# A change to a kernel

A Trainium2 kernel in Tile. Each change is traced through the code before it is run; then its result is given, and at the end why.

## The inputs

From the reference program:

~~~python
D_MODEL = 2048
BATCH = 1
SEQ = 512
DEPTH = 2
GRID_W = 64
EPS = 1e-6
A_HEADS = 8
A_DK = 128
A_DV = 128
A_CHUNK = 64
CONV_W = 5
B_HEADS = 8
B_KV_HEADS = 2
B_HD = 128
Q_BLOCK = 128
ROPE_THETA = 10000.0
C_WIDTH = 2048
C_GROUPS = 16
C_CHUNK = 128
A_W = A_HEADS * A_DK
B_W = B_HEADS * B_HD
B_KV_W = B_KV_HEADS * B_HD
IN0_SIZES = (A_W, A_W, A_HEADS * A_DV, A_HEADS * A_DV, 4 * A_HEADS, B_W, B_KV_W, B_KV_W, B_W)
kernel_name = "hybrid_deltanet_gqa_gmlp_encoder"
_drawn_inputs = setup_inputs
def setup_inputs(seed: int = 0) -> dict:
    key = jax.random.key(seed)
    ks = jax.random.split(key, 20)
    ne = (DEPTH + 1) // 2
    no = DEPTH // 2
    f32 = jnp.float32
    def nrm(k, shape, scale):
        return jax.random.normal(k, shape, f32) * scale
    in0 = sum(IN0_SIZES)
    x = nrm(ks[0], (BATCH, SEQ, D_MODEL), 1.0)
    norm0_g = 1.0 + nrm(ks[1], (ne, D_MODEL), 0.02)
    w_in0 = nrm(ks[2], (ne, D_MODEL, in0), D_MODEL ** -0.5)
    conv0_w = nrm(ks[3], (ne, CONV_W, 3 * A_W), CONV_W ** -0.5)
    a_log0 = jnp.log(jax.random.uniform(ks[4], (ne, 2, A_HEADS), f32, 1.0, 16.0))
    dt = jnp.exp(jax.random.uniform(ks[5], (ne, 2, A_HEADS), f32, math.log(1e-3), math.log(1e-1)))
    dt_bias0 = dt + jnp.log(-jnp.expm1(-dt))
    a_onorm_g0 = 1.0 + nrm(ks[6], (ne, A_DV), 0.02)
    b_qnorm_g0 = 1.0 + nrm(ks[7], (ne, B_HD), 0.02)
    b_knorm_g0 = 1.0 + nrm(ks[8], (ne, B_HD), 0.02)
    w_out0 = nrm(ks[9], (ne, A_HEADS * A_DV + B_W, D_MODEL), (A_HEADS * A_DV + B_W) ** -0.5)
    norm1_g = 1.0 + nrm(ks[10], (no, D_MODEL), 0.02)
    w_in1 = nrm(ks[11], (no, D_MODEL, 3 * C_WIDTH), D_MODEL ** -0.5)
    c_ln_g1 = 1.0 + nrm(ks[12], (no, C_WIDTH), 0.02)
    c_ln_b1 = nrm(ks[13], (no, C_WIDTH), 0.02)
    c_ws1 = nrm(ks[14], (no, C_GROUPS, C_CHUNK, C_CHUNK), C_CHUNK ** -0.5)
    c_bs1 = 1.0 + nrm(ks[15], (no, C_GROUPS, C_CHUNK), 0.01)
    w_out1 = nrm(ks[16], (no, C_WIDTH, D_MODEL), C_WIDTH ** -0.5)
    return {"x": x, "norm0_g": norm0_g, "w_in0": w_in0, "conv0_w": conv0_w, "a_log0": a_log0,
            "dt_bias0": dt_bias0, "a_onorm_g0": a_onorm_g0, "b_qnorm_g0": b_qnorm_g0,
            "b_knorm_g0": b_knorm_g0, "w_out0": w_out0, "norm1_g": norm1_g, "w_in1": w_in1,
            "c_ln_g1": c_ln_g1, "c_ln_b1": c_ln_b1, "c_ws1": c_ws1, "c_bs1": c_bs1, "w_out1": w_out1}
def setup_inputs(seed=0):
    import zlib
    import numpy as np
    out = dict(_drawn_inputs(seed))
    spreads = {}
    factors = {'norm0_g': 3.696,
     'a_onorm_g0': 5.965,
     'b_qnorm_g0': 8.0,
     'b_knorm_g0': 8.0,
     'norm1_g': 3.789,
     'c_ln_g1': 8.0,
     'c_ln_b1': 8.0,
     'c_bs1': 8.0}
    for name, (base, spread) in spreads.items():
        noise = np.random.default_rng([zlib.crc32(name.encode()), seed]).standard_normal(out[name].shape)
        drawn = base * np.exp(spread * noise) if base else spread * noise
        out[name] = jnp.asarray(drawn.astype(out[name].dtype))
    for name, factor in factors.items():
        out[name] = (out[name] * factor).astype(out[name].dtype)
    return out
~~~

## The kernel

This version passes the check below. Parts that the changes do not touch are left out, as marked.

~~~python
from contextlib import ExitStack
import concourse.bass as bass
import concourse.tile as tile
from concourse import mybir
from concourse.masks import make_identity
from concourse._compat import with_exitstack
F32 = mybir.dt.float32
F32R = mybir.dt.float32r
AF = mybir.ActivationFunctionType
ALU = mybir.AluOpType
AX = mybir.AxisListType
P = 128
D = 2048
T = 512
NT = T // P
KT = D // P
H = 8
C = 64
NC = T // C
EPS = 1e-6
RSQ = 128.0 ** -0.5
@with_exitstack
def encoder(ctx: ExitStack, tc: tile.TileContext, x, norm0_g, w_in0, conv0_w, a_log0, dt_bias0,
# ... lines 24 to 29 left out
    sb = ctx.enter_context(tc.tile_pool(name="sb", bufs=1))
    ps = ctx.enter_context(tc.tile_pool(name="ps", bufs=1, space=bass.MemoryType.PSUM))
    dr = ctx.enter_context(tc.tile_pool(name="dr", bufs=1, space=bass.MemoryType.DRAM))
    n_ = [0]
    def uid(s):
        n_[0] += 1
        return f"{s}_{n_[0]}"
    def big(s, shape, dt=F32):
        return sb.tile(shape, dt, tag="big", bufs=8, name=uid(s))
    def m4(s, shape, dt=F32):
        return sb.tile(shape, dt, tag="m4", bufs=6, name=uid(s))
    def st(s, shape, dt=F32):
        return sb.tile(shape, dt, tag="st", bufs=12, name=uid(s))
    def tiny(s, shape):
        return sb.tile(shape, F32, tag="tiny", bufs=8, name=uid(s))
    def acc(s="acc"):
        return ps.tile([P, 512], F32, tag="acc", bufs=4, name=uid(s))
    def aux(s="aux"):
        return ps.tile([P, 512], F32, tag="aux", bufs=2, name=uid(s))
    def chain(s="chain"):
        return ps.tile([P, 512], F32, tag="chain", bufs=2, name=uid(s))
    def cst(s, shape, dt=F32):
        return sb.tile(shape, dt, tag=s, bufs=1, name=s)
    mm = nc.tensor.matmul
    ident = cst("ident", [P, P])
    make_identity(nc, ident)
    nhalf = cst("nhalf", [P, 16])
    nc.gpsimd.memset(nhalf, -0.5)
    ones = cst("ones", [P, P])
    nc.gpsimd.memset(ones, 1.0)
    def rsqrt(o, i):
        nc.gpsimd.tensor_tensor(o, i, nhalf[: i.shape[0], : i.shape[1]], op=ALU.pow)
    def transpose(o, i, k=P):
        nc.tensor.transpose(out=o, in_=i, identity=ident[:k, :k])
    al_d = dr.tile([3, 16, T], F32, name="al_d")
    kv_d = dr.tile([T, 2, 1024], F32, name="kv_d")
    g1_d = dr.tile([2, H, 4, C, C], F32, name="g1_d")
    g2_d = dr.tile([2, H, 4, C, C], F32, name="g2_d")
    u_d = dr.tile([P, 2, C * C], F32, name="u_d")
    e_d = dr.tile([3, P, 1024], F32, name="e_d")
    o_d = dr.tile([2, T, 1024], F32, name="o_d")
    ag_d = dr.tile([T, 1024], F32, name="ag_d")
    bg_d = dr.tile([H, P, T], F32, name="bg_d")
    bq_d = dr.tile([T, 1024], F32, name="bq_d")
    bk_d = dr.tile([T, 256], F32, name="bk_d")
    yb_d = dr.tile([H, P, T], F32, name="yb_d")
    x1_d = dr.tile([T, D], F32, name="x1_d")
    class Lane:
        def __init__(self, width):
            self.todo, self.credit, self.width = [], 0.0, width
        def add(self, gen, par=False):
            self.todo.append([gen, 0, par])
        def active(self):
            n = 1
            while n < min(self.width, len(self.todo)) and self.todo[n][2] and self.todo[n - 1][2]:
                n += 1
            return self.todo[:n]
        def busy(self):
            return any(z[1] <= 1 for z in self.active())
        def run(self, budget, w=1.0):
            for z in self.active():
                z[1] -= w
            self.credit = min(self.credit + budget, 1.0)
            while self.credit > 0:
                z = next((z for z in self.active() if z[1] < 0.35), None)
                if z is None:
                    self.credit = min(self.credit, 0.0)
                    return
                try:
                    c = next(z[0])
                except StopIteration:
                    self.todo.remove(z)
                    continue
                if c < 0:
                    z[1] = -c
                else:
                    self.credit -= c
        def drain(self):
            while self.todo:
                self.run(1.0)
    RATE = 0.42
    RATES = {'V0': 0.44, 'K1': 0.36, 'BG0': 0.44, 'BQ0': 0.46, 'A1': 0.4, 'Q1': 0.38, 'K0': 0.38}
    ST = [1, 4, 6, 9, 11, 14]
    front, back, side = Lane(2), Lane(4), Lane(1)
    done, pend = set(), []
    def spill(dst, src, wait=4, eng=None):
        pend.append([wait, dst, src, eng or nc.sync])
    def stored(key, wait=4):
        pend.append([wait, None, key, None])
    def tick(w=1.0):
        for z in pend:
            z[0] -= w
        while pend and pend[0][0] < 0.35:
            _, dst, src, eng = pend.pop(0)
            if dst is None:
                done.add(src)
            else:
                eng.dma_start(dst, src)
    def sub(w, dve):
        dve *= w
        tick(w)
        if front.busy() and back.busy():
            f = 0.75 if ("scan", 1) in done else 0.35 if len(front.todo) <= 4 else 0.45 if "W" in done else 0.55
            front.run(f * dve, w)
            back.run((1.0 - f) * dve, w)
        else:
            front.run(dve, w)
            back.run(dve, w)
        side.run(1.0, w)
    groups = []
    def group(name, w, c0, n, tr=False):
        groups.append((name, w, c0, n, tr))
    group("A2", wi0, 3776, 352)
    for nm, c0 in (("K0", 1024), ("K1", 1536), ("Q0", 0), ("Q1", 512)):
        group(nm, wi0, c0, 512, True)
    cols_of = {"V0": (2048, 512, True), "V1": (2560, 512, True), "A0": (3072, 352, False), "A1": (3424, 352, False),
               "BQ0": (4128, 512, False), "BQ1": (4640, 512, False), "BKV": (5152, 512, False)}
    ORD = "V0 BQ0 V1 BQ1 BKV A0 A1".split()
    for nm in ORD:
        group(nm, wi0, *cols_of[nm])
    for nm, c0 in (("BG0", 5664), ("BG1", 6176)):
        group(nm, wi0, c0, 512, True)
    for j in range(4):
        group(f"O{j}", wo0, j * 512, 512)
# ... lines 154 to 158 left out
    for j in range(4):
        group(f"R{j}", wo1, j * 512, 512)
    slabs = [(gi, q) for gi in range(len(groups)) for q in range(KT // 2)]
    raws, splits = {}, {}
    LOOK = 2
    def load_raw(qi):
        if qi >= len(slabs) or qi in raws:
            return
        gi, q = slabs[qi]
        _, w, c0, n, _ = groups[gi]
        raw = sb.tile([P, 2, 512], F32, tag="raw", bufs=3, name=uid("raw"))
        nc.sync.dma_start(raw[:, :, :n], w[q * 256:(q + 1) * 256, c0:c0 + n].rearrange("(a p) c -> p a c", p=P))
        raws[qi] = raw
    def split(i):
        if i >= 2 * len(slabs) or i in splits:
            return
        qi, a = divmod(i, 2)
        n = groups[slabs[qi][0]][3]
        raw = raws[qi]
        hi = sb.tile([P, 512], F32R, tag="whi", bufs=LOOK + 1, name=uid("whi"))
        lo = sb.tile([P, 512], F32R, tag="wlo", bufs=LOOK + 1, name=uid("wlo"))
# ... lines 180 to 186 left out
    def warm(func):
        nc.scalar.activation(wrm, nhalf[:, 0:1], func)
    def proj(name, act, evac, first=None, late=None, func=None, tail=None):
        i0 = pos[0]
        nm, _, _, n, tr = groups[i0 // KT]
        assert nm == name, (nm, name)
        banks = [acc() for _ in range(4)]
        half = chain() if tail is not None else None
        rate = RATES.get(name, RATE) if i0 < 14 * KT else 0.45
        def part(i, b):
            last = i == i0 + KT - 1
            if tail is None or b < 3:
                part_(i, b, banks[b], slice(0, n))
                if last:
                    evac(b, banks[b])
                return
            for c, bank in ((0, banks[3]), (256, half)):
                part_(i, b, bank, slice(c, c + 256))
                if last:
                    tail(b, bank[:, 0:256], c)
        def part_(i, b, bank, cs):
# ... lines 208 to 212 left out
            if tr:
                mm(pt, lhsT=hi[:, s], rhs=ah, start=f, stop=False)
                mm(pt, lhsT=hi[:, s], rhs=al, start=False, stop=False)
                mm(pt, lhsT=lo[:, s], rhs=ah, start=False, stop=l)
            else:
                mm(pt, lhsT=ah[:, s], rhs=hi[:, cs], start=f, stop=False)
                mm(pt, lhsT=ah[:, s], rhs=lo[:, cs], start=False, stop=False)
                mm(pt, lhsT=al[:, s], rhs=hi[:, cs], start=False, stop=l)
        tl = LOOK + 1 if tail is not None else 0
        for i in range(i0, i0 + KT - tl):
            for z in range(LOOK + 1 if i else 1):
                split(i + z)
            if late is not None and i == i0 + 10:
# ... lines 226 to 228 left out
            for b in range(4):
                if first is not None and (b == 2 or i == 0 and b == 1):
                    next(first, None)
                part(i, b)
                sub(n / 512, rate)
# ... lines 234 to 241 left out
        pos[0] = i0 + KT
    hT_h = [big("hTh", [P, 8, T], F32R) for _ in range(2)]
    hT_l = [big("hTl", [P, 8, T], F32R) for _ in range(2)]
    xts = [big("xt", [P, 2, D]) for _ in range(2)]
    rows = st("rows", [P, P])
    cvr = st("cvr", [P, P])
    def load_x(c0, n):
        for i in range(2):
            nc.sync.dma_start(xts[i][:, :, c0:c0 + n],
                              x2[i * 256:(i + 1) * 256, c0:c0 + n].rearrange("(t p) c -> p t c", p=P))
    for qi in range(2):
        raws[qi] = sb.tile([P, 2, 512], F32, tag="raw", bufs=3, name=uid("raw"))
    def load_half(k):
        _, w, c0, n, _ = groups[0]
        nc.scalar.dma_start(raws[k // 2][:, k % 2, :n], w[k * P:(k + 1) * P, c0:c0 + n])
# ... lines 257 to 276 left out
    def x_turn(k):
        pt = chain("xk") if k % 2 else aux("xk")
        for t in range(NT):
            transpose(pt[:, t * P:(t + 1) * P], xts[t // 2][:, t % 2, k * P:(k + 1) * P])
        g = gcol[:, k:k + 1]
        hi = hT_h[k // 8][:, k % 8, :]
        nc.scalar.activation(hi, pt, AF.Copy, scale=g)
        nc.vector.scalar_tensor_tensor(hT_l[k // 8][:, k % 8, :], pt, g, hi.bitcast(F32), ALU.mult, ALU.subtract)
    def x_sq(q, t):
        jk = m4("jk", [P, 512])
        nc.scalar.activation(jk, xts[t // 2][:, t % 2, q * 512:(q + 1) * 512], AF.Square, accum_out=ssx[:, t, q:q + 1])
    def busy_pe(n):
        pt = aux("idle")
        for _ in range(n):
            mm(pt[:, 0:P], lhsT=ones, rhs=ones, start=True, stop=True)
    AHEAD = 2
    busy_pe(5)
# ... lines 294 to 321 left out
    def norm_row():
        dg = st("dg0", [P, NT, P])
        for t in range(NT):
            nc.vector.tensor_scalar(dg[:, t, :], ident, rs0[:, t:t + 1], None, ALU.mult)
        yield -3
        pt = aux()
        for t in range(NT):
            mm(pt[:, t * P:(t + 1) * P], lhsT=ones, rhs=dg[:, t, :], start=True, stop=True)
        nc.scalar.copy(rs0B, pt)
        yield 0.5
    def act_in(hs, ls):
        def f(k):
            return hs[k // 8][:, k % 8, :], ls[k // 8][:, k % 8, :]
        return f
    act0 = act_in(hT_h, hT_l)
    al_ps = []
    def evac_ag(c0, n):
        def f(t, pt):
            na = min(n, 1024 - c0)
            s = st("ag", [P, 352])
            nc.scalar.activation(s[:, :na], pt[:, :na], AF.Silu, scale=rs0[:, t:t + 1])
            spill(ag_d[t * P:(t + 1) * P, c0:c0 + na], s[:, :na])
            if n > na:
                if not al_ps:
                    al_ps.append(st("al", [P, NT, 64]))
                    nc.gpsimd.memset(al_ps[0], 0.0)
                nc.vector.tensor_scalar(al_ps[0][:, t, :].rearrange("p (g z) -> p g z", g=2)[:, :, 0:16],
                                        pt[:, na:na + 32].rearrange("p (g z) -> p g z", g=2), rs0[:, t:t + 1], None,
                                        ALU.mult)
# ... lines 351 to 353 left out
    sstat = cst("sstat", [P, H, NT])
    def conv_silu(kind, blk, s, dst):
        v = st("cv", [P, T])
        tp = lambda j: taps[:, j * 24 + blk:j * 24 + blk + 1]
        nc.scalar.activation(v, s, AF.Copy, scale=tp(2))
        yield -1
# ... lines 360 to 365 left out
        if kind == "v":
            nc.scalar.activation(dst, v, AF.Silu)
        else:
            nc.scalar.activation(dst, v.rearrange("p (c e i) -> p c e i", e=2, i=C), AF.Silu)
    def sumsq(src, h, z):
        nc.scalar.activation(z.rearrange("p (c e i) -> p c e i", e=2, i=C), src, AF.Square)
        yield -3
        pt = aux("ssq")
        for t in range(NT):
            transpose(pt[:, t * P:(t + 1) * P], z[:, t * P:(t + 1) * P])
        nc.vector.tensor_reduce(sstat[:, h, :], pt.rearrange("p (t d) -> p t d", t=NT), AX.X, ALU.add)
        yield 0.6
    def spill_nat(src4, j, h):
        yield -3
        pt = aux()
        for t in range(NT):
            transpose(pt[:, t * P:(t + 1) * P], src4(t))
        s = st("nat", [P, NT, P])
        nc.scalar.copy(s, pt.rearrange("p (t d) -> p t d", t=NT))
        yield -5
        nc.sync.dma_start(kv_d[:, j, h * P:(h + 1) * P].rearrange("(t p) d -> p t d", p=P), s)
    def force(key):
        n = 0
        while key not in done:
            n += 1
            assert n < 3000, key
            tick()
            front.run(1.0)
            back.run(1.0)
            side.run(1.0)
    def until(*keys):
        while not all(k in done for k in keys):
            yield -1
    def conv_gen(kind, g, b, s):
        h = g * 4 + b
        yield from conv_gen_(kind, g, b, s)
        done.add((kind, h))
    def conv_gen_(kind, g, b, s):
        h = g * 4 + b
        if kind == "v":
            yield from conv_silu("v", 16 + h, s, s)
            yield from spill_nat(lambda t: s[:, t * P:(t + 1) * P], 1, h)
            return
        kv = kqT[g][:, b].rearrange("p (c e) i -> p c e i", e=4)
        dst = kv[:, :, 1:3, :] if kind == "k" else kv[:, :, 0::3, :]
        yield from conv_silu(kind, (8 if kind == "k" else 0) + h, s, dst)
        if kind == "q":
            yield from sumsq(dst, h, s)
        else:
            flat = kqT[g][:, b].rearrange("p c i -> p (c i)")
            yield from spill_nat(lambda t: flat[:, t * 256 + 64:t * 256 + 192], 0, h)
    def evac_conv(kind, g):
        def f(b, pt):
            s = st("cs", [P, T])
            nc.vector.tensor_mul(s, pt, rs0B)
            front.add(conv_gen(kind, g, b, s), True)
        return f
    def evac_bg(g):
        def f(b, pt):
            s = st("bg", [P, T])
            nc.vector.tensor_mul(s, pt, rs0B)
            spill(bg_d[g * 4 + b], s)
        return f
    def kq_chunk(h, c):
        return kqT[h // 4][:, h % 4, 2 * c:2 * c + 2, :].rearrange("p a i -> p (a i)")
    c1S = cst("c1S", [P, NC, H])
    c2S = cst("c2S", [P, NC, H])
    c3S = cst("c3S", [P, NC, H])
    rkS = cst("rkS", [P, NC, H])
    glB = cst("glB", [P, P])
    def batch():
# ... lines 437 to 446 left out
        pt = aux()
# ... lines 448 to 464 left out
        for d in range(2):
            for e in range(2):
                q = d * 64 + e * 32
                src = al_d[:, d * 8:d * 8 + 8, :].rearrange("j h (c f) -> j h c f", f=P)[:, :, :, e * C:(e + 1) * C]
                nc.sync.dma_start(axb[q:q + 32], src.rearrange("j h c f -> (h c) j f"))
        delta, beta, rk = (bsA[:, i, :] for i in range(3))
        rowM, colM = (bsA[:, i, :] for i in range(4, 6))
# ... lines 472 to 504 left out
        pg = aux()
        mm(pg[:, 0:P], lhsT=ones, rhs=dg, start=True, stop=True)
        nc.vector.tensor_copy(glB, pg[:, 0:P])
        yield 2.0
        B = 32
# ... lines 510 to 512 left out
        for z, (r0, k0) in enumerate(blks):
            dq = m4("dq", sh)
            row, col = (lambda t, r0=r0: t[:, r0:r0 + B].unsqueeze(2).to_broadcast(sh)), \
                (lambda t, k0=k0: t[:, k0:k0 + B].unsqueeze(1).to_broadcast(sh))
            nc.vector.tensor_tensor(dq, row(delta), col(delta), op=ALU.subtract)
            if z < 2:
                nc.gpsimd.affine_select(out=dq, in_=dq, pattern=[[1, B], [-1, B]], compare_op=ALU.is_ge,
                                        fill=-1e30, base=0, channel_multiplier=0)
            dqs.append((dq, row, col))
            yield 1.15
        yield -6
# ... lines 524 to 526 left out
        M = big("M", [P, 4, B, B])
# ... lines 528 to 542 left out
        nc.vector.tensor_copy(rowM[b], rk[b])
        nc.vector.tensor_copy(colM[f], rk[f])
        nc.vector.tensor_mul(colM[b], beta[b], rk[b])
        yield 0.8
        for z in range(3):
            dq, row, col = dqs[z]
            for y in (dq, row(rowM), col(colM)):
                nc.vector.tensor_tensor(M[:, z], M[:, z], y, op=ALU.mult)
                yield 1.15
        W = big("W", [P, 4, B, B])
        nc.gpsimd.memset(W[:, 0:2], 0.0)
        nc.gpsimd.affine_select(out=W[:, 0:2], in_=W[:, 0:2], pattern=[[0, 2], [1, B], [-1, B]],
                                compare_op=ALU.not_equal, fill=1.0, base=0, channel_multiplier=0)
        nc.scalar.copy(M[64:128, 3].rearrange("p j i -> p i j"), M[64:128, 2])
        spill(e_d[0, 0:64], M[0:64, 2].rearrange("p a b -> p (a b)"))
        spill(e_d[0, 64:128], M[64:128, 3].rearrange("p a b -> p (a b)"))
        prs = st("pr", [P, 2, 256])
        for j in range(B - 1):
            m, n = B - 1 - j, j + 1
            sj = [P, 2, m, n]
            pr = prs[:, :, 0:m * n].rearrange("p z (a b) -> p z a b", b=n)
            nc.vector.tensor_tensor(pr, M[:, 0:2, j + 1:, j:j + 1].to_broadcast(sj),
                                    W[:, 0:2, j:j + 1, 0:n].to_broadcast(sj), op=ALU.mult)
            nc.vector.tensor_tensor(W[:, 0:2, j + 1:, 0:n], W[:, 0:2, j + 1:, 0:n], pr, op=ALU.subtract)
            yield 0.2 + m * n / 340.0
        f, b = slice(0, 64), slice(64, 128)
        brow = lambda q, z: beta[q, z * B:z * B + B].unsqueeze(2).to_broadcast([64, B, B])
        nc.vector.tensor_tensor(W[b, 1], W[b, 1], brow(b, 1), op=ALU.mult)
        nc.vector.tensor_tensor(W[f, 0], W[f, 0], beta[f, 0:B].unsqueeze(1).to_broadcast([64, B, B]), op=ALU.mult)
        flat = lambda z, r: W[r, z].rearrange("p a b -> p (a b)")
        nc.gpsimd.dma_start(e_d[1, b], flat(0, b))
        done.add("W")
        yield 1.2
        yield -2
        nc.scalar.copy(W[f, 3].rearrange("p j i -> p i j"), W[f, 1])
        nc.scalar.copy(W[b, 3].rearrange("p j i -> p i j"), W[b, 1])
        yield -2
        um = u_d[:, 0, :].rearrange("p (j i) -> p j i", i=C)
        h0, h1 = slice(0, B), slice(B, C)
        nc.gpsimd.dma_start(e_d[1, f], flat(3, f))
        nc.gpsimd.dma_start(e_d[2, f], flat(0, f))
        nc.gpsimd.dma_start(e_d[2, b], flat(3, b))
        eb = big("eb", [P, 8, 512])
        back.add(merge(0, eb, um[f, 0:B, B:C]), True)
        back.add(merge(1, eb, um[b, B:C, 0:B]), True)
        back.add(chunk_a(dqs, blks), True)
        nc.scalar.copy(W[f, 2].rearrange("p j i -> p i j"), W[f, 0])
        nc.vector.tensor_tensor(M[f, 1], W[f, 3], brow(f, 1), op=ALU.mult)
        nc.vector.tensor_tensor(M[b, 0], W[b, 0], brow(b, 0), op=ALU.mult)
        dd = st("dd", [P, 4, 2, C])
        tabs = ((c1, c1S, 1), (eg, c2S, 0), (c3, c3S, 0), (rk, rkS, 0))
        for i, (src, _, _) in enumerate(tabs):
            nc.vector.tensor_copy(dd[:, i], src.unsqueeze(1).to_broadcast([P, 2, C]))
        done.add("dd")
        yield 2.0
        yield -2
        for dst, src in ((um[f, h0, h0], W[f, 2]), (um[f, h1, h1], M[f, 1]), (um[b, h0, h0], M[b, 0]),
                         (um[b, h1, h1], W[b, 1])):
            nc.gpsimd.dma_start(dst, src)
        yield -2
        pt = aux()
        for i in range(4):
            transpose(pt[:, i * P:(i + 1) * P], dd[:, i].rearrange("p a b -> p (a b)"))
        cT = st("cT", [P, 4, P])
        nc.scalar.copy(cT, pt.rearrange("p (i a) -> p i a", i=4))
        yield -2
        for i, (_, dst, sw) in enumerate(tabs):
            cv = cT[:, i].rearrange("p (d e h c) -> p d e c h", d=2, e=2, h=H)
            for hf in range(2):
                e = hf ^ sw
                r = slice(hf * 64, hf * 64 + 64)
                nc.vector.tensor_copy(dst[r, e::2, :], cv[r, 0, e])
                nc.vector.tensor_copy(dst[r, 1 - e::2, :][:, ::-1, :], cv[r, 1, e])
            yield 0.4
        done.add("tabs")
    def chunk_a(dqs, blks):
        B = 32
        f, b = slice(0, 64), slice(64, 128)
        yield from until("G2")
        ua = u_d[:, 1, :].rearrange("p (j i) -> p j i", i=C)
        at = [((slice(k0, k0 + B), slice(r0, r0 + B)), (slice(r0, r0 + B), slice(k0, k0 + B))) for r0, k0 in blks]
        gqs = {}
        def gq_load(z):
            gqs[z] = m4("gq", [P, B, B])
            for d in range(2):
                nc.gpsimd.dma_start(gqs[z][d * 64:d * 64 + 64], g2_d[:, :, :, at[z][d][0], at[z][d][1]].rearrange(
                    "e h c j i -> (e h c) j i"))
        gq_load(0)
        yield from until("dd")
        gq_load(1)
        yield -10
        for z in range(3):
            gq, dq = gqs[z], dqs[z][0]
            nc.vector.tensor_tensor(gq[f], gq[f], dq[f].rearrange("p a b -> p b a"), op=ALU.mult)
            yield 1.15
            nc.vector.tensor_tensor(gq[b], gq[b], dq[b], op=ALU.mult)
            yield 1.15
            if z == 0:
                gq_load(2)
            for d, q in enumerate((f, b)):
                spill(ua[q, at[z][d][0], at[z][d][1]], gq[q])
            if z == 0:
                yield -3
        stored("A2")
        yield from until("A2", "tabs")
        back.add(scan())
        back.add(attention())
        side.add(queries())
    def merge(d, eb, dst):
        yield -6
        for w in (1, 0, 2):
            src = e_d[w, d * 64:d * 64 + 64, :].rearrange("q x -> (q x)").rearrange("(g p i) -> p g i", p=P, i=32)
            nc.gpsimd.dma_start(eb[:, d * 3 + w, :].rearrange("p (g i) -> p g i", i=32), src)
            yield -2
        yield -11
        src = eb[:, d * 3 + 1, :]
        for w in range(2):
            pt = chain("mg")
            for g in range(16):
                gs = slice(g * 32, g * 32 + 32)
                for m in range(4):
                    r = slice(m * 32, m * 32 + 32)
                    mm(pt[r, gs], lhsT=eb[r, d * 3 + 2 * w, gs], rhs=src[r, gs], start=True, stop=True)
                if g % 4 == 3:
                    yield -1
            z = eb[:, 6 + w, :] if d == 0 else eb[:, 3 + w, :]
            nc.scalar.activation(z, pt, AF.Copy, scale=(-1.0 if w else 1.0))
            src = z
            yield -2
        yield -2
        dv = dst.rearrange("(g m) j i -> m j g i", m=4)
        for m in range(4):
            nc.gpsimd.dma_start(dv[m], src[m * 32:m * 32 + 32].rearrange("p (g i) -> p g i", i=32))
        done.add(("T", d))
    def gram(dst, kind):
        for h in range(H):
            yield from until(("k", h), (kind, h))
            kv = kqT[h // 4][:, h % 4].rearrange("p (c e) i -> p c e i", e=4)
            pt = aux("gm")
            for c in range(4):
                for e in range(2):
                    kk = kv[:, c, 1 + e, :]
                    mm(pt[e * C:(e + 1) * C, c * C:(c + 1) * C], lhsT=kk, rhs=kk if kind == "k" else kv[:, c, 3 * e, :],
                       start=True, stop=True)
            s = st("G", [P, 4, C])
            nc.scalar.copy(s, pt[:, 0:256].rearrange("p (c z) -> p c z", c=4))
            for e in range(2):
                spill(dst[e, h].rearrange("c j i -> j c i"), s[e * C:(e + 1) * C])
            yield 0.6
        stored(("g", kind))
        yield from until(("g", kind))
    def gram_q():
        yield from gram(g2_d, "q")
        nc.vector.tensor_scalar(eps_o, sstat, EPS, P * EPS, ALU.add, ALU.mult)
        done.add("G2")
    def scan():
        S = m4("S", [P, 4, 2, P])
        VD = m4("VD", [P, 4, 2, P])
        nc.gpsimd.memset(VD, 0.0)
        TA = [m4("TA", [P, 2, 4, P]) for _ in range(2)]
        for z in TA:
            nc.gpsimd.memset(z, 0.0)
        uv = u_d.rearrange("(d e h c) w (j i) -> d e c w j h i", d=2, e=2, h=H, i=C)
        steps = [(g, s) for g in range(2) for s in range(NC)]
        slab = {}
        def halves(s):
            pf = s % 2
            return s, NC - 1 - s, slice(pf * 64, pf * 64 + 64), slice(64 - pf * 64, 128 - pf * 64)
        def load(it):
            if it >= len(steps):
                return
            g, s = steps[it]
            cf, cb, rf, rb = halves(s)
            ta = TA[it % 2]
            kv = m4("kv", [P, 2, 512])
            for d, c, r in ((0, cf, rf), (1, cb, rb)):
                for w in range(2):
                    nc.sync.dma_start(ta[r, w, :, r], uv[d, c % 2, c // 2, w][:, g * 4:g * 4 + 4, :])
                nc.sync.dma_start(kv[r], kv_d[c * C:(c + 1) * C, :, g * 512:(g + 1) * 512])
            slab[it] = (ta, kv, st("ob", [P, 4, P]))
        def s1(it, b):
            g, s = steps[it]
            cf, cb, rf, rb = halves(s)
            ta, kv, ob = slab[it]
            h = g * 4 + b
            hs = slice(b * P, (b + 1) * P)
            pt = chain("sc")
            wk = st("wk", [P, 3, P])
            R = wk[:, 0, :]
            if s == 0:
                nc.vector.tensor_scalar(R, kv[:, 1, hs], -1.0, None, ALU.mult)
            else:
                mm(pt[:, 0:128], lhsT=kq_chunk(h, cf), rhs=S[:, b, 0, :], start=True, stop=True)
                mm(pt[:, 128:256], lhsT=kq_chunk(h, cb), rhs=S[:, b, 1, :], start=True, stop=True)
                nc.vector.scalar_tensor_tensor(R[rf], pt[rb, 0:128], c1S[rb, s, h:h + 1], kv[rf, 1, hs],
                                               ALU.mult, ALU.subtract)
                nc.vector.scalar_tensor_tensor(R[rb], pt[rf, 128:256], c1S[rf, s, h:h + 1], kv[rb, 1, hs],
                                               ALU.mult, ALU.subtract)
            return pt, wk
        def s2(it, b, pt, wk):
            g, s = steps[it]
            cf, cb, rf, rb = halves(s)
            ta, kv, ob = slab[it]
            h = g * 4 + b
            mm(pt[:, 256:384], lhsT=ta[:, 0, b, :], rhs=wk[:, 0, :], start=True, stop=True)
            nc.scalar.activation(wk[:, 1, :], pt[:, 256:384], AF.Copy, scale=rkS[:, s, h:h + 1])
            if s < NC - 1:
                vd = VD[:, (s % 2) * 2 + b % 2]
                nc.scalar.activation(vd[rf, 0, :], pt[rf, 256:384], AF.Copy, scale=c3S[rf, s, h:h + 1])
                nc.scalar.activation(vd[rb, 1, :], pt[rb, 256:384], AF.Copy, scale=c3S[rb, s, h:h + 1])
        def s3(it, b, pt, wk):
            g, s = steps[it]
            cf, cb, rf, rb = halves(s)
            ta, kv, ob = slab[it]
            h = g * 4 + b
            hs = slice(b * P, (b + 1) * P)
            vn, oi = wk[:, 1, :], wk[:, 2, :]
            mm(pt[:, 384:512], lhsT=ta[:, 1, b, :], rhs=vn, start=True, stop=True)
            if s < NC - 1:
                vd = VD[:, (s % 2) * 2 + b % 2]
                su = aux("su")
                mm(su[:, 0:256], lhsT=kv[:, 0, hs], rhs=vd.rearrange("p a b -> p (a b)"), start=True, stop=True)
            if s == 0:
                nc.scalar.activation(ob[:, b, :], pt[:, 384:512], AF.Copy, scale=-1.0)
            else:
                nc.scalar.copy(oi, pt[:, 384:512])
            if s < NC - 1:
                if s == 0:
                    nc.scalar.activation(S[:, b], su[:, 0:256].rearrange("p (a b) -> p a b", a=2), AF.Copy, scale=-1.0)
                else:
                    for d, c in ((0, cf), (1, cb)):
                        pi = d * 64 + (c % 2) * 32 + h * 4 + c // 2
                        nc.vector.scalar_tensor_tensor(S[:, b, d, :], S[:, b, d, :], glB[:, pi:pi + 1],
                                                       su[:, d * P:(d + 1) * P], ALU.mult, ALU.subtract)
            if s > 0:
                nc.vector.scalar_tensor_tensor(ob[rf, b, :], pt[rf, 0:128], c2S[rf, s, h:h + 1], oi[rf],
                                               ALU.mult, ALU.subtract)
                nc.vector.scalar_tensor_tensor(ob[rb, b, :], pt[rb, 128:256], c2S[rb, s, h:h + 1], oi[rb],
                                               ALU.mult, ALU.subtract)
            if b == 3:
                for d, c, r in ((0, cf, rf), (1, cb, rb)):
                    spill(o_d[d, c * C:(c + 1) * C, g * 512:(g + 1) * 512],
                                        ob[r].rearrange("p a b -> p (a b)"))
                slab.pop(it)
                load(it + 2)
        yield from until(("T", 0), ("T", 1), "A2", *[("v", h) for h in range(4)])
        load(0)
        load(1)
        yield -15
        prev = None
        for it in range(len(steps)):
            if it == NC:
                s3(*prev)
                prev = None
            if it == NC - 3:
                yield from until(*[("v", h) for h in range(4, H)])
            for b in range(4):
                z = s1(it, b)
                yield -1
                if prev is not None:
                    s3(*prev)
                yield -2
                s2(it, b, *z)
                yield -1
                prev = (it, b, *z)
        s3(*prev)
        stored(("scan", 1))
        yield from until(("scan", 1))
        front.add(ya_out(0), True)
        front.add(ya_out(1), True)
    kTV = [None]
    att = [None]
    gqk = cst("gqk", [P, 2, P])
    nc.gpsimd.dma_start(gqk[:, 0, :], b_qnorm_g0[0:1, :].to_broadcast([P, P]))
    nc.gpsimd.dma_start(gqk[:, 1, :], b_knorm_g0[0:1, :].to_broadcast([P, P]))
    def evac_bq(g):
        def f(t, pt):
            z = st("bq", [P, 512])
            nc.scalar.activation(z, pt, AF.Copy, scale=rs0[:, t:t + 1])
            spill(bq_d[t * P:(t + 1) * P, g * 512:(g + 1) * 512], z)
        return f
    def evac_bkv(t, pt):
        if kTV[0] is None:
            kTV[0] = big("kTV", [P, 4, 1024], F32R)
            att[0] = big("att", [P, 8, NT, P])
        vh = kTV[0][:, 2, t * 256:(t + 1) * 256]
        nc.scalar.activation(vh, pt[:, 256:512], AF.Copy, scale=rs0[:, t:t + 1])
        z = st("bk", [P, 256])
        nc.scalar.activation(z, pt[:, 0:256], AF.Copy, scale=rs0[:, t:t + 1])
        spill(bk_d[t * P:(t + 1) * P, :], z)
        nc.vector.scalar_tensor_tensor(kTV[0][:, 3, t * 256:(t + 1) * 256], pt[:, 256:512], rs0[:, t:t + 1],
                                       vh.bitcast(F32), ALU.mult, ALU.subtract)
    def tables():
        for w in range(2):
            nc.sync.dma_start(att[0][:, 2 * w], cos_t.rearrange("(t p) d -> p t d", p=P))
            nc.sync.dma_start(att[0][:, 2 * w + 1], sin_t.rearrange("(t p) d -> p t d", p=P))
        yield -6
        yield from until("BKV")
        for w in (1, 0):
            g = gqk[:, w, :]
            c = att[0][:, 2 * w]
            nc.gpsimd.tensor_tensor(c, c, g.unsqueeze(1).to_broadcast([P, NT, P]), op=ALU.mult)
            yield -2
            z = att[0][:, 2 * w + 1].rearrange("p t (a b f) -> p t a b f", a=2, b=2)
            gs = g.rearrange("p (a b f) -> p a b f", a=2, b=2)
            for b in range(2):
                for a in range(2):
                    zz = z[:, :, a, b, :]
                    nc.gpsimd.tensor_tensor(zz, zz, gs[:, a, 1 - b, :].unsqueeze(1).to_broadcast([P, NT, 32]),
                                            op=ALU.mult)
            yield -2
    heads = [(1, bk_d[:, n * P:(n + 1) * P]) for n in range(2)] + [(0, bq_d[:, h * P:(h + 1) * P]) for h in range(H)]
    def load_head(i):
        if i < len(heads):
            nc.sync.dma_start(att[0][:, 4 + i % 2], heads[i][1].rearrange("(t p) d -> p t d", p=P))
    def rope(i):
# ... lines 859 to 861 left out
        t1, t2 = tb[:, 6], tb[:, 7]
        if i + 1 < len(heads):
            yield from until("BQ0" if i < 5 else "BQ1")
            load_head(i + 1)
        r = tiny("r", [P, 2, NT])
# ... lines 867 to 871 left out
        yield -2
        sw = lambda z: z.rearrange("p t (a b f) -> p t a b f", a=2, b=2)
        for a in range(2):
            for b in range(2):
# ... lines 876 to 887 left out
    def head_turn(v, hi, lo):
        pq = aux("pq")
        for t in range(NT):
            transpose(pq[:, t * P:(t + 1) * P], v[:, t, :])
        nc.scalar.copy(hi, pq)
        nc.vector.tensor_sub(lo, pq, hi.bitcast(F32))
    def keys():
        yield from tables()
        for n in range(2):
            if n == 0:
                load_head(0)
                yield -6
            v = yield from rope(n)
            head_turn(v, kTV[0][:, 0, n * T:(n + 1) * T], kTV[0][:, 1, n * T:(n + 1) * T])
            yield 0.6
        done.add("keys")
    qqs = {}
    def queries():
        yield from until("keys")
        for h in range(H):
            v = yield from rope(2 + h)
            yield from until(("score", h - 2) if h >= 2 else ("scan", 1))
            qq = m4("qq", [P, 2, T], F32R)
            head_turn(v, qq[:, 0, :], qq[:, 1, :])
            qqs[h] = qq
            done.add(("qq", h))
            yield -1
    def attention():
        N = H * NT
        items, pts, vals = {}, {}, []
        def score(i):
# ... lines 919 to 924 left out
            sc = chain("at")
            mm(sc, lhsT=qq[:, 0, s], rhs=kh, start=True, stop=False)
            mm(sc, lhsT=qq[:, 0, s], rhs=kl, start=False, stop=False)
            mm(sc, lhsT=qq[:, 1, s], rhs=kh, start=False, stop=True)
            items[i] = sc
            if t == NT - 1:
                done.add(("score", h))
        def least(i):
            mx = tiny("mx", [P, 4])
            nc.vector.tensor_reduce(mx[:, 1:2], items[i], AX.X, ALU.min)
            items[i] = (items[i], mx)
        def expo(i):
            sc, mx = items[i]
            p = st("p", [P, T])
            nc.scalar.activation(p, sc, AF.Exp, bias=mx[:, 1:2], scale=-1.0, accum_out=mx[:, 2:3])
            items[i] = (p, mx)
            if i == N - 1:
                done.add("expo")
        def normal(i):
            p, mx = items[i]
            nc.vector.reciprocal(mx[:, 3:4], mx[:, 2:3])
            if i % 2:
                nc.scalar.activation(p, p, AF.Copy, scale=mx[:, 3:4])
            else:
                nc.vector.tensor_scalar(p, p, mx[:, 3:4], None, ALU.mult)
        def turn(i):
            m, t = divmod(i, 2)
            p, _ = items.pop(i)
            if t == 0:
                pts[m] = [m4("pT", [P, NT, 256], F32R) for _ in range(2)]
            pp = aux("at")
            for k in range(NT):
                transpose(pp[:, k * P:(k + 1) * P], p[:, k * P:(k + 1) * P])
            pv = pp.rearrange("p (k q) -> p k q", k=NT)
            hi = pts[m][0][:, :, t * P:(t + 1) * P]
            nc.scalar.copy(hi, pv)
            items[i] = (pts[m][1][:, :, t * P:(t + 1) * P], pv, hi.bitcast(F32))
        def rest(i):
            nc.vector.tensor_sub(*items.pop(i))
        def value(m):
# ... lines 965 to 968 left out
            for w, x_ in ((2, ph), (3, ph), (2, pl)):
                for k in range(NT):
                    v = kTV[0][:, w, k * 256 + n * P:k * 256 + n * P + P]
                    mm(po, lhsT=v, rhs=x_[:, k, :], start=(w == 2 and x_ is ph and k == 0),
                       stop=(x_ is pl and k == NT - 1))
            yo = st("yo", [P, 256])
# ... lines 975 to 979 left out
        B = 4
        at = {}
        for i in range(N):
            for o, (f, z) in enumerate(stages):
                at.setdefault(B * i + z, []).append((o, f, i))
            if i % 2:
                at.setdefault(B * i + ST[5], []).append((9, value, i // 2))
        n0 = [4 * B * h for h in range(H)]
        for n in range(max(at) + 1):
            if n in n0:
                yield from until(("qq", n0.index(n)))
            for _, f, i in sorted(at.get(n, []), key=lambda z: z[0]):
                f(i)
            yield -1
# ... lines 994 to 996 left out
    def yb_in():
        yield from until("BG")
        ybT[:] = [big("ybTh", [P, H, T], F32R), big("ybTl", [P, H, T], F32R)]
        yo, sg = big("yo", [P, H, T]), big("sgb", [P, H, T])
        ready = 0
        def load():
            nonlocal ready
            while ready < H and ("yb", ready) in done:
                nc.sync.dma_start(yo[:, ready, :], yb_d[ready])
                nc.sync.dma_start(sg[:, ready, :], bg_d[ready])
                ready += 1
# ... lines 1008 to 1012 left out
        for h in range(H):
# ... lines 1014 to 1021 left out
            yield 0.6
            eng = nc.gpsimd if h % 2 else nc.vector
            eng.tensor_tensor(ybT[1][:, h, :], yo[:, h, :], ybT[0][:, h, :].bitcast(F32), op=ALU.subtract)
            done.add(("ybT", h))
            yield 0.4
    def ya_out(g):
        yield from until(("scan", 1), "A0", "A1")
        yaT[g] = big("yaT", [P, 2, 4, T], F32R)
        gs = slice(g * 512, (g + 1) * 512)
        ld = {}
        def load(t):
            if t < NT:
                ld[t] = [st(z, [P, 4, P]) for z in ("of", "ob2", "ag2")]
                for z, src in zip(ld[t], (o_d[0], o_d[1], ag_d)):
                    nc.sync.dma_start(z, src[t * P:(t + 1) * P, gs].rearrange("p (h d) -> p h d", h=4))
        load(0)
        yield -8
# ... lines 1039 to 1070 left out
    for g in range(2):
        kqT[g] = big("kqT", [P, 4, 16, C])
    back.add(batch(), True)
    proj("K0", act0, evac_conv("k", 0))
    proj("K1", act0, evac_conv("k", 1))
    proj("Q0", act0, evac_conv("q", 0))
    proj("Q1", act0, evac_conv("q", 1))
    front.add(gram_q(), True)
    evs = {"V0": evac_conv("v", 0), "V1": evac_conv("v", 1), "A0": evac_ag(0, 352), "A1": evac_ag(352, 352),
           "BQ0": evac_bq(0), "BQ1": evac_bq(1), "BKV": evac_bkv}
    for nm in ORD:
# ... lines 1082 to 1087 left out
        if nm == "BKV":
            front.add(keys(), True)
    proj("BG0", act0, evac_bg(0))
    proj("BG1", act0, evac_bg(1))
# ... lines 1092 to 1095 left out
    def act_y(k):
        if k < 8:
            force(("ya", k // 4))
            return yaT[k // 4][:, 0, k % 4, :], yaT[k // 4][:, 1, k % 4, :]
        force(("ybT", k - 8))
        return ybT[0][:, k - 8, :], ybT[1][:, k - 8, :]
    def out0_group(j):
        js = slice(j * 512, (j + 1) * 512)
        xr = []
        def load():
            for t in range(NT):
                xr.append(st("xr", [P, 512]))
                nc.sync.dma_start(xr[t], x2[t * P:(t + 1) * P, js])
        def evac(t, pt):
            z = xr[t]
            nc.vector.tensor_add(z, pt, z)
            spill(x1_d[t * P:(t + 1) * P, js], z)
            jk = st("jk", [P, 512])
            nc.scalar.activation(jk, z, AF.Square, accum_out=ss1[:, t, j:j + 1])
        proj(f"O{j}", act_y, evac, late=load)
        front.add(h1_turn(j, xr))
    def h1_turn(j, xr):
        yield -2
        for a in range(4):
            k = j * 4 + a
            if k % 8 == 0:
                h1_h.append(big("h1h", [P, 8, T], F32R))
                h1_l.append(big("h1l", [P, 8, T], F32R))
            pt = aux()
            for t in range(NT):
# ... lines 1126 to 1139 left out
    bst = sb.tile([P, 120], F32, tag="taps", bufs=1, name="bst")[:, 0:96].rearrange("p (t j s) -> p t j s", t=NT, j=4)
    vt = []
    def evac_v1(j):
        def f(t, pt):
            if not vt:
                vt.extend(big("vt", [P, 2, D]) for _ in range(2))
            z = vt[t // 2][:, t % 2, j * 512:(j + 1) * 512]
            nc.scalar.activation(z, pt, AF.Gelu, scale=rs1[:, t:t + 1])
            front.add(stats(z, t, j))
        return f
    def stats(z, t, j):
        nc.vector.bn_stats(bst[:, t, j, :], z)
        yield 0.6
    for j in range(4):
        proj(f"VV{j}", act1, evac_v1(j), func=AF.Gelu if j == 0 else None)
    def layer_norm1():
        lg = [[m4("lg", [P, 1024]) for _ in range(2)] for _ in range(2)]
        for i, src in enumerate((c_ln_g1, c_ln_b1)):
            for hf in range(2):
                nc.gpsimd.dma_start(lg[i][hf], src[0:1, hf * 1024:(hf + 1) * 1024].to_broadcast([P, 1024]))
        for t in range(NT):
            mv = tiny("mv", [P, 4])
# ... lines 1162 to 1175 left out
    def gate_evac(sgs):
        def f(t, pt):
            if t % 2 == 0:
                sgs.append(m4("sg1", [P, 2, 512]))
            nc.scalar.activation(sgs[t // 2][:, t % 2, :], pt, AF.Silu, scale=rs1[:, t:t + 1])
        return f
    def u_evac(us):
        def f(t, pt):
            if t % 2 == 0:
                us.append(m4("u1", [P, 2, 512]))
            nc.scalar.activation(us[t // 2][:, t % 2, :], pt, AF.Gelu, scale=rs1[:, t:t + 1])
        return f
# ... lines 1188 to 1204 left out
        def v_split(a):
            g = j * 4 + a
            cs = slice(g * P, (g + 1) * P)
            vh = st("vh", [P, NT, P], F32R)
            vl = st("vl", [P, NT, P], F32R)
            for i in range(2):
                nc.scalar.copy(vh[:, 2 * i:2 * i + 2, :], vt[i][:, :, cs])
                nc.vector.tensor_sub(vl[:, 2 * i:2 * i + 2, :], vt[i][:, :, cs],
                                     vh[:, 2 * i:2 * i + 2, :].bitcast(F32))
            vhl[a] = (vh.rearrange("p n c -> p (n c)"), vl.rearrange("p n c -> p (n c)"))
        def z_out(a):
            g = j * 4 + a
            if g % 8 == 0:
                zT[g // 8] = big("zT", [P, 8, T])
            pz = aux("pz")
            for t in range(NT):
                transpose(pz[:, t * P:(t + 1) * P], us[t // 2][:, t % 2, a * P:(a + 1) * P])
            nc.scalar.copy(zT[g // 8][:, g % 8, :], pz)
# ... lines 1223 to 1254 left out
        src = zT[k // 8][:, k % 8, :]
# ... lines 1256 to 1258 left out
    def z_splits():
        for k in range(2, KT):
            yield from until(("z", k // 4))
            z_split(k)
            yield 0.6
# ... lines 1264 to 1269 left out
    def actz(k):
        force(("zs", k))
        return zs[k]
# ... lines 1273 to 1277 left out
        def evac(t, pt):
            nc.vector.tensor_add(xr[t], pt, xr[t])
            if j < 3:
                spill(out2[t * P:(t + 1) * P, js], xr[t])
            else:
                nc.sync.dma_start(out2[t * P:(t + 1) * P, js], xr[t])
        def tail(t, pt, c):
            z = xr[t][:, c:c + 256]
            nc.vector.tensor_add(z, pt, z)
            eng = nc.scalar if c else nc.sync
            eng.dma_start(out2[t * P:(t + 1) * P, j * 512 + c:j * 512 + c + 256], z)
# ... lines 1289 to 1291 left out
_INS = ["x", "norm0_g", "w_in0", "conv0_w", "a_log0", "dt_bias0", "a_onorm_g0", "b_qnorm_g0", "b_knorm_g0",
        "w_out0", "norm1_g", "w_in1", "c_ln_g1", "c_ln_b1", "c_ws1", "c_bs1", "w_out1"]
_OUTS = [((1, 512, 2048), "float32")]
def _rope_tables():
    import numpy as np
    t = np.arange(T)
    nf = P // 4
    inv = np.float32(10000.0) ** (-np.arange(nf, dtype=np.float32) / np.float32(nf))
    row = (t // 64).astype(np.float32)[:, None] * inv
    col = (t % 64).astype(np.float32)[:, None] * inv
    cos = np.concatenate([np.cos(row), np.cos(row), np.cos(col), np.cos(col)], axis=-1)
    sin = np.concatenate([-np.sin(row), np.sin(row), -np.sin(col), np.sin(col)], axis=-1)
    return np.ascontiguousarray(cos, dtype=np.float32), np.ascontiguousarray(sin, dtype=np.float32)
def kernel(**inputs):
# ... lines 1306 to 1313 left out
    for name, a in [(n, inputs[n]) for n in _INS] + [("cos_t", cos), ("sin_t", sin)]:
        a = _np.ascontiguousarray(a)
        arrays[f"in_{name}_dram"] = a
        args.append(nc.dram_tensor(f"in_{name}_dram", a.shape, _mybir.dt.from_np(a.dtype), kind="ExternalInput").ap())
    for i, (shape, dtype) in enumerate(_OUTS):
        dt = _mybir.dt.from_np(_np.dtype(dtype))
        args.append(nc.dram_tensor(f"out_{i}_dram", shape, dt, kind="ExternalOutput").ap())
# ... lines 1321 to 1327 left out
~~~

## The check

Each version is built for the chip and then run in the instruction-level simulator with its race detector on. The run must end, and the outputs must be finite and agree with the reference within bounds. A version can fail by a data race, a semaphore race, a deadlock, NaN or inf, wrong values, a read of memory that it has not written, or a refusal by the build. The simulator fills memory that was never written with NaN and refuses most reads of bytes that still belong to an earlier tile. Tile gives a tile its slot at its first write; tiles of one tag take their slots in the order in which the code first writes them, while other ready work may be reordered; a deadlock over slots is found when the kernel is built.

## Change 1, to the kernel above

~~~diff
--- before.py
+++ after.py
@@ -77,8 +77,8 @@
     class Lane:
         def __init__(self, width):
             self.todo, self.credit, self.width = [], 0.0, width
-        def add(self, gen, par=False):
-            self.todo.append([gen, 0, par])
+        def add(self, gen, par=False, first=False):
+            self.todo.insert(0 if first else len(self.todo), [gen, 0, par])
         def active(self):
             n = 1
             while n < min(self.width, len(self.todo)) and self.todo[n][2] and self.todo[n - 1][2]:
@@ -582,9 +582,9 @@
         nc.gpsimd.dma_start(e_d[1, f], flat(3, f))
         nc.gpsimd.dma_start(e_d[2, f], flat(0, f))
         nc.gpsimd.dma_start(e_d[2, b], flat(3, b))
-        eb = big("eb", [P, 8, 512])
-        back.add(merge(0, eb, um[f, 0:B, B:C]), True)
-        back.add(merge(1, eb, um[b, B:C, 0:B]), True)
+        fl = lambda t, z, q: t[:, z].rearrange("p a b -> p (a b)")[:, q * 512:q * 512 + 512]
+        back.add(merge(0, (fl(M, 2, 0), fl(M, 2, 1), fl(M, 3, 0)), um[f, 0:B, B:C]), True, True)
+        back.add(merge(1, (fl(W, 0, 0), fl(W, 0, 1), fl(W, 3, 0)), um[b, B:C, 0:B]), True, True)
         back.add(chunk_a(dqs, blks), True)
         nc.scalar.copy(W[f, 2].rearrange("p j i -> p i j"), W[f, 0])
         nc.vector.tensor_tensor(M[f, 1], W[f, 3], brow(f, 1), op=ALU.mult)
@@ -596,16 +596,15 @@
         done.add("dd")
         yield 2.0
         yield -2
-        for dst, src in ((um[f, h0, h0], W[f, 2]), (um[f, h1, h1], M[f, 1]), (um[b, h0, h0], M[b, 0]),
-                         (um[b, h1, h1], W[b, 1])):
-            nc.gpsimd.dma_start(dst, src)
-        yield -2
         pt = aux()
         for i in range(4):
             transpose(pt[:, i * P:(i + 1) * P], dd[:, i].rearrange("p a b -> p (a b)"))
         cT = st("cT", [P, 4, P])
         nc.scalar.copy(cT, pt.rearrange("p (i a) -> p i a", i=4))
-        yield -2
+        yield -3
+        for dst, src in ((um[f, h0, h0], W[f, 2]), (um[f, h1, h1], M[f, 1]), (um[b, h0, h0], M[b, 0]),
+                         (um[b, h1, h1], W[b, 1])):
+            nc.gpsimd.dma_start(dst, src)
         for i, (_, dst, sw) in enumerate(tabs):
             cv = cT[:, i].rearrange("p (d e h c) -> p d e c h", d=2, e=2, h=H)
             for hf in range(2):
@@ -649,23 +648,23 @@
         back.add(attention())
         side.add(queries())
     def merge(d, eb, dst):
-        yield -6
+        yield -4
         for w in (1, 0, 2):
             src = e_d[w, d * 64:d * 64 + 64, :].rearrange("q x -> (q x)").rearrange("(g p i) -> p g i", p=P, i=32)
-            nc.gpsimd.dma_start(eb[:, d * 3 + w, :].rearrange("p (g i) -> p g i", i=32), src)
+            nc.gpsimd.dma_start(eb[w].rearrange("p (g i) -> p g i", i=32), src)
             yield -2
-        yield -11
-        src = eb[:, d * 3 + 1, :]
+        yield -14
+        src = eb[1]
         for w in range(2):
             pt = chain("mg")
             for g in range(16):
                 gs = slice(g * 32, g * 32 + 32)
                 for m in range(4):
                     r = slice(m * 32, m * 32 + 32)
-                    mm(pt[r, gs], lhsT=eb[r, d * 3 + 2 * w, gs], rhs=src[r, gs], start=True, stop=True)
+                    mm(pt[r, gs], lhsT=eb[2 * w][r, gs], rhs=src[r, gs], start=True, stop=True)
                 if g % 4 == 3:
                     yield -1
-            z = eb[:, 6 + w, :] if d == 0 else eb[:, 3 + w, :]
+            z = eb[w]
             nc.scalar.activation(z, pt, AF.Copy, scale=(-1.0 if w else 1.0))
             src = z
             yield -2
@@ -788,7 +787,7 @@
         yield from until(("T", 0), ("T", 1), "A2", *[("v", h) for h in range(4)])
         load(0)
         load(1)
-        yield -15
+        yield -12
         prev = None
         for it in range(len(steps)):
             if it == NC:
@@ -801,9 +800,10 @@
                 yield -1
                 if prev is not None:
                     s3(*prev)
-                yield -2
+                yield -1 if steps[it][1] == 0 else -2
                 s2(it, b, *z)
-                yield -1
+                if steps[it][1] < NC - 1:
+                    yield -1
                 prev = (it, b, *z)
         s3(*prev)
         stored(("scan", 1))
~~~

### Trace

**Step 1. The hunks.**
- `Lane.add` gains `first`; insertion goes to index 0 or the end of `todo`.
- In `batch`, the `big` tile `eb` ([P, 8, 512]) goes. `merge` receives three [P, 512] views instead: from M (`M[:,2]` both halves, `M[:,3]` first half) and from W (`W[:,0]` both halves, `W[:,3]` first half).
- The four `um` DMAs move below the `cT` copy; one pause becomes -3.
- `merge`: pauses -6 to -4 and -11 to -14; indices become `eb[w]`, `eb[1]`, `eb[2 * w]`; result `z = eb[w]`.
- `scan`: pauses -15 to -12; -1 instead of -2 when s is 0; the last pause is skipped when s is 7.

**Step 2. Lane insertion.** Does inserting during `run` break the loop? `batch` runs inside `c = next(z[0])`, with `z` held as an object, so `z[1] = -c` and `self.todo.remove(z)` still find the right entry. After the adds the list is [merge1, merge0, batch, chunk_a], if batch was alone. All carry `par=True`, so `active()` returns four with width 4. If other entries stood behind batch, chunk_a still comes after them as before. The generators start with `[gen, 0, par]`, so each runs to `yield -4` at its first turn, and no merge instruction is emitted before batch reaches its next `yield 2.0`. `scan()` is added without `par`; it is reached only when the entries ahead are gone or as a lone first entry, and its own `until(("T", 0), ("T", 1), "A2", ...)` holds it anyway. The Python side ends.

**Step 3. Shapes of the views.** `M[:, 2]` flattened is [P, 1024]; q=0 gives columns 0..511, q=1 gives 512..1023. The DRAM source `e_d[w, d*64:d*64+64]` holds 64*1024 = 65536 values, equal to 16*128*32, so `g` is 16 and `eb[w].rearrange("p (g i) -> p g i", i=32)` is [128, 16, 32]. These match. M and W are F32, as `eb` was by default, so the matmul operand dtype is unchanged.

**Step 4. Does a merge overwrite anything still to be read in M?** merge 0 writes `M[:,2]` and the first half of `M[:,3]`, on all partitions. The readers of those are `nc.scalar.copy(M[64:128, 3]..., M[64:128, 2])` and the two spills into `e_d[0]`. The spills wait 4 units in `pend`, after which the tick emits their DMAs. Could they still be pending when merge 0 loads? The 31-trip loop costs 31*0.2 + 5456/340, about 22 credits, and credit is capped at 1.0 per run, so at least 20 ticks pass; two `yield -2` and `yield -4` follow. If a tick is a fraction w, is that 4 units? The rate is below 0.5 per unit of w, so 22 credits need more than 40 units. The spills are emitted first, and the later load of M is ordered after them as a tracked write after read. The remaining planes `M[f,1]` and `M[b,0]` lie at indices 1 and 0, outside merge 0's views.

**Step 5. The same for W.** merge 1 writes `W[:,0]` and the first half of `W[:,3]`. The readers:
- `e_d[1, b]` from `W[b,0]`, `e_d[1, f]` from `W[f,3]`, `e_d[2, f]` from `W[f,0]`, `e_d[2, b]` from `W[b,3]`: all emitted before the `back.add` lines.
- `nc.scalar.copy(W[f, 2]..., W[f, 0])`, `M[f, 1]` from `W[f, 3]`, `M[b, 0]` from `W[b, 0]`: these stand after the adds, but before the next yield. By step 2 no merge DMA can be emitted between.

The late `um` DMAs read `W[f,2]`, `M[f,1]`, `M[b,0]`, `W[b,1]`; none is in a merge's views. So the moved block reads intact planes even when the merges load first.

**Step 6. The in-place merge arithmetic.** For w=0: lhsT `eb[0]`, rhs `eb[1]`, result into `eb[0]` after the 64 matmuls. The activation reads `pt`, which those matmuls write, so it follows them, and its write to the lhsT plane is a later write after read. For w=1: lhsT `eb[2]`, rhs `eb[0]`, result into `eb[1]`, whose last reader was w=0. The old d=1 indices were 3, 4, 5 with z at 3 and 4: the same scheme. The old d=0 case put z in 6 and 7; nothing rereads `eb[0]` or `eb[1]` in their first meaning. The final DMAs use `src = eb[1]`. Values are equal.

**Step 7. PSUM in merge.** The matmul for strip m reads rows 32m.. and writes partitions 32m.. of one chain bank. The PSUM page of the Trainium skill says that writes from different row tiles collide in the same bank and quadrant, while different quadrants do not. Here each row tile has its own quadrant; the output slices did not change.

**Step 8. Is `um` complete before `scan` loads it?** The four diagonal DMAs are emitted before `done.add("tabs")`, and `chunk_a` passes `until("A2", "tabs")` before adding scan. The off-diagonal blocks are emitted before `done.add(("T", d))`, which scan awaits. `u_d` is a DRAM tile, so the loads wait on those writes. The other off-diagonal blocks are not written by any changed line, so their contents are as before.

**Step 9. Slots of tag `big`.** Eight: two hTh, two hTl, two xt, two kqT; M and W follow on xt's release. Previously `eb` needed a ninth tile and took whatever was freed first. Now kTV and att come next, and M and W are released only when their merges and the `um` DMAs end. Does a merge wait on kTV or att? It needs the e_d planes, two chain banks and gpsimd DMAs; none comes from the BKV evacuation. The `um` DMAs come before `cT`'s consumers and do not read it. If kTV must wait, BKV's acc banks are held and the A0 matmuls wait; merge uses chain, not acc. The attention and scan chain tiles come after T. No cycle appears in the printed lines, and one fewer big tile is requested.

**Step 10. scan pauses.** `yield -1 if ... else -2` parses as a conditional value. The emission order s1(n), s3(n-1), s2(n) stays. With the final pause gone at s=7, s1(n+1) follows s2(n) directly: chain holds n and n+1, two tiles, since s3(n-1) was already emitted. At it=8, `s3(*prev)` comes before s1. VD use is guarded by `s < NC - 1` as before. Only interleaving with other lanes shifts, which also shifts the order of `st` first writes (12 slots). The left-out parts of rope and score are not judged.

**Step 11. Weighing.** The riskiest new access is merge 1's DMA into `W[:,0]` and `W[:,3]` while batch still reads those planes; it is closed by the absence of a yield between `back.add` and the `M[b, 0]` product. The remaining risk is the slot and lane order around kTV and att, for which no cycle was found. The forecast is a pass.

Verdict before the run: it passes the check (chance of passing: 83 in 100).

### Result

The version passed the check. It also gave the right result on a Trainium2 chip.

## Why change 1 passed

A near version deadlocked:

~~~text
DeadlockException: Deadlock detected!
Tile eb_476_2916 (needed by I-2991, InstDMACopy from kernel.py::654) is waiting for a slot of tag 'big' of pool 'sb' (bufs=8); all of that tag's slots are held by M_322_1882, W_380_2259, hTh_1_88, hTh_2_89, hTl_3_90, hTl_4_91, kqT_102_609, kqT_103_610.
Tile whi_522_3254 (needed by I-3256, InstTensorCopy from kernel.py::180) is waiting for a slot of tag 'whi' of pool 'sb' (bufs=3); all of that tag's slots are held by whi_511_3123, whi_515_3149, whi_518_3169.
[cut]
~~~

From that version to this one:

~~~diff
--- before.py
+++ after.py
@@ -583,7 +583,7 @@
         nc.gpsimd.dma_start(e_d[2, f], flat(0, f))
         nc.gpsimd.dma_start(e_d[2, b], flat(3, b))
-        eb = big("eb", [P, 8, 512])
-        back.add(merge(0, eb, um[f, 0:B, B:C]), True, True)
-        back.add(merge(1, eb, um[b, B:C, 0:B]), True, True)
+        fl = lambda t, z, q: t[:, z].rearrange("p a b -> p (a b)")[:, q * 512:q * 512 + 512]
+        back.add(merge(0, (fl(M, 2, 0), fl(M, 2, 1), fl(M, 3, 0)), um[f, 0:B, B:C]), True, True)
+        back.add(merge(1, (fl(W, 0, 0), fl(W, 0, 1), fl(W, 3, 0)), um[b, B:C, 0:B]), True, True)
         back.add(chunk_a(dqs, blks), True)
         nc.scalar.copy(W[f, 2].rearrange("p j i -> p i j"), W[f, 0])
@@ -652,8 +652,8 @@
         for w in (1, 0, 2):
             src = e_d[w, d * 64:d * 64 + 64, :].rearrange("q x -> (q x)").rearrange("(g p i) -> p g i", p=P, i=32)
-            nc.gpsimd.dma_start(eb[:, d * 3 + w, :].rearrange("p (g i) -> p g i", i=32), src)
+            nc.gpsimd.dma_start(eb[w].rearrange("p (g i) -> p g i", i=32), src)
             yield -2
         yield -14
-        src = eb[:, d * 3 + 1, :]
+        src = eb[1]
         for w in range(2):
             pt = chain("mg")
@@ -662,8 +662,8 @@
                 for m in range(4):
                     r = slice(m * 32, m * 32 + 32)
-                    mm(pt[r, gs], lhsT=eb[r, d * 3 + 2 * w, gs], rhs=src[r, gs], start=True, stop=True)
+                    mm(pt[r, gs], lhsT=eb[2 * w][r, gs], rhs=src[r, gs], start=True, stop=True)
                 if g % 4 == 3:
                     yield -1
-            z = eb[:, 6 + w, :] if d == 0 else eb[:, 3 + w, :]
+            z = eb[w]
             nc.scalar.activation(z, pt, AF.Copy, scale=(-1.0 if w else 1.0))
             src = z
~~~

The easiest break is the slot of a ninth `big` tile. In the near version eight live tiles hold all eight slots: M, W, two hTh, two hTl, two kqT. The merge's first load, `nc.gpsimd.dma_start(eb[:, d * 3 + w, :]...`, is the first write of `eb`, and the message says that I-2991 waits for a `big` slot.

M and W cannot free until the `um` DMAs have read `W[f, 2]`, `M[f, 1]`, `M[b, 0]` and `W[b, 1]`. Those DMAs now stand after `cT` and `yield -3`, while the merges go to the front of the lane and pause only -4. So the `eb` load is probably issued first on the same gpsimd queue, and the `um` DMAs stand behind it. This is the likely cycle; the message is cut and names no release. In the kernel before change 1 the `um` loop stood before the transposes and the merge paused -6, so the `um` DMAs came first.

The version that passes requests no `big` tile in place of `eb`. `fl(M, 2, 0)` and its fellows are dead planes of M and W, so the loads need no slot, and the late `um` DMAs read other planes. The rule comes from the message and code: a first write needs a free slot.

The trace in hindsight. The forecast was right. Steps 4 and 5 decide it: every earlier reader of the reused planes is emitted before the merge loads, and the late `um` reads are disjoint. Step 9 counts the slots correctly, and the message confirms its eight holders, but it never tests the moved `um` DMAs against the merge loads on the gpsimd queue, which is where `eb` likely closed the cycle. Step 7 is false: "while different quadrants do not" is measured on the PSUM page for two different engines; for two row tiles the page quotes AWS barring one bank at a time, and reports collisions measured in one bank and quadrant. The chip run gave right results here. Step 10 left rope and score open; the pass settles that doubt.

To carry over. When loads are moved ahead of the last readers of tiles whose tag is full, check whether a load's first write needs the slot that those later readers must free, especially on one queue. Reusing dead planes needs each plane's last reader checked.
